# Summing the two halves of the paired gate tiles: moved from GpSimd arithmetic to accumulating DMAs, with the handshake to the Scalar engine rescaled

A Trainium2 kernel in raw Bass, reviewed for correctness before it was run.

## The reference

~~~python
import math
import jax, jax.numpy as jnp
from jax import lax
import numpy as np
D_MODEL = 2048
BATCH = 1
SEQ = 256
DEPTH = 1
BW = D_MODEL // 4
N_BRANCH = 3
HG_HEADS = 4
HG_DIM = BW // HG_HEADS
HG_CHUNK = 16
S5_GROUP = 16
S5_GROUPS = BW // S5_GROUP
S5_STATE = 64
DT_MIN = 0.001
DT_MAX = 0.1
SB_HEADS = 4
SB_DIM = BW // SB_HEADS
SB_BLOCK = 128
D_FF = 256 * ((8 * D_MODEL // 3 + 255) // 256)
CONV_W = 3
EPS = 1e-6
IN_COLS = 8 * BW + N_BRANCH * D_MODEL
kernel_name = "hybrid_hgrn2_s5_stickbreak_block"
def rms_norm(x, g):
    xf = x.astype(jnp.float32)
    y = xf * lax.rsqrt(jnp.mean(xf * xf, axis=-1, keepdims=True) + EPS)
    return (y * g.astype(jnp.float32)).astype(x.dtype)
def hgrn2_mixer(q, f_logit, i_in, g, lb, norm_g):
    f32 = jnp.float32
    B_, L_, _ = q.shape
    nc = L_ // HG_CHUNK
    lb = lb.astype(f32)
    logf = jnp.logaddexp(jnp.log(lb), jnp.log1p(-lb) + jax.nn.log_sigmoid(f_logit.astype(f32)))
    k = -jnp.expm1(logf)
    def to_chunks(t):
        return t.astype(f32).reshape(B_, nc, HG_CHUNK, HG_HEADS, HG_DIM).transpose(1, 0, 3, 2, 4)
    qc, kc, vc, lfc = to_chunks(q), to_chunks(k), to_chunks(i_in), to_chunks(logf)
    causal = jnp.tril(jnp.ones((HG_CHUNK, HG_CHUNK), dtype=bool))
    def step(S, inp):
        qb, kb, vb, lfb = inp
        b = jnp.cumsum(lfb, axis=2)
        diff = b[:, :, :, None, :] - b[:, :, None, :, :]
        decay = jnp.exp(jnp.where(causal[:, :, None], diff, -jnp.inf))
        scores = jnp.einsum('bhtd,bhsd,bhtsd->bhts', qb, kb, decay)
        o = scores @ vb + jnp.einsum('bhtd,bhde->bhte', qb * jnp.exp(b), S)
        b_last = b[:, :, -1:, :]
        S_new = jnp.exp(b_last[:, :, 0, :, None]) * S + jnp.einsum(
            'bhsd,bhse->bhde', kb * jnp.exp(b_last - b), vb)
        return S_new, o
    S0 = jnp.zeros((B_, HG_HEADS, HG_DIM, HG_DIM), f32)
    _, o = lax.scan(step, S0, (qc, kc, vc, lfc))
    o = o.transpose(1, 0, 3, 2, 4).reshape(B_, L_, HG_HEADS, HG_DIM)
    o = o * lax.rsqrt(jnp.mean(o * o, axis=-1, keepdims=True) + EPS)
    o = o.reshape(B_, L_, BW) * norm_g.astype(f32) * jax.nn.silu(g.astype(f32))
    return o.astype(q.dtype)
def s5_mixer(u, a_re, a_im, b_re, b_im, c_re, c_im, d_skip, log_dt, w_glu):
    f32 = jnp.float32
    B_, L_, _ = u.shape
    uf = u.astype(f32)
    ug = uf.reshape(B_, L_, S5_GROUPS, S5_GROUP)
    dt = jnp.exp(log_dt.astype(f32))[:, None]
    lr, li = a_re.astype(f32), a_im.astype(f32)
    mag = jnp.exp(lr * dt)
    ab_re, ab_im = mag * jnp.cos(li * dt), mag * jnp.sin(li * dt)
    den = lr * lr + li * li
    nr, ni = ab_re - 1.0, ab_im
    z_re = (nr * lr + ni * li) / den
    z_im = (ni * lr - nr * li) / den
    br, bi = b_re.astype(f32), b_im.astype(f32)
    bb_re = z_re[..., None] * br - z_im[..., None] * bi
    bb_im = z_re[..., None] * bi + z_im[..., None] * br
    bu_re = jnp.einsum('gnc,blgc->blgn', bb_re, ug)
    bu_im = jnp.einsum('gnc,blgc->blgn', bb_im, ug)
    a_sc_re = jnp.broadcast_to(ab_re, bu_re.shape)
    a_sc_im = jnp.broadcast_to(ab_im, bu_im.shape)
    def combine(e1, e2):
        a1r, a1i, b1r, b1i = e1
        a2r, a2i, b2r, b2i = e2
        return (a2r * a1r - a2i * a1i, a2r * a1i + a2i * a1r,
                a2r * b1r - a2i * b1i + b2r, a2r * b1i + a2i * b1r + b2i)
    _, _, xs_re, xs_im = lax.associative_scan(combine, (a_sc_re, a_sc_im, bu_re, bu_im), axis=1)
    y = (jnp.einsum('gcn,blgn->blgc', c_re.astype(f32), xs_re)
         - jnp.einsum('gcn,blgn->blgc', c_im.astype(f32), xs_im))
    y = y.reshape(B_, L_, BW) + d_skip.astype(f32) * uf
    a = jax.nn.gelu(y)
    hg = a @ w_glu.astype(f32)
    out = hg[..., :BW] * jax.nn.sigmoid(hg[..., BW:])
    return out.astype(u.dtype)
def stick_breaking_mixer(q, k, v, q_g, k_g):
    f32 = jnp.float32
    B_, L_, _ = q.shape
    def heads(t):
        return t.astype(f32).reshape(B_, L_, SB_HEADS, SB_DIM).transpose(0, 2, 1, 3)
    qh = rms_norm(heads(q), q_g)
    kh = rms_norm(heads(k), k_g)
    vh = heads(v)
    nb = L_ // SB_BLOCK
    scale = SB_DIM ** -0.5
    outs = []
    for i in range(nb):
        n = i + 1
        qb = qh[:, :, i * SB_BLOCK:(i + 1) * SB_BLOCK]
        kb = kh[:, :, :n * SB_BLOCK].reshape(B_, SB_HEADS, n, SB_BLOCK, SB_DIM)
        vb = vh[:, :, :n * SB_BLOCK].reshape(B_, SB_HEADS, n, SB_BLOCK, SB_DIM)
        q_pos = i * SB_BLOCK + jnp.arange(SB_BLOCK)
        k_pos = jnp.arange(n * SB_BLOCK).reshape(n, SB_BLOCK)
        mask = k_pos[None] < q_pos[:, None, None]
        z = jnp.einsum('bhqd,bhnkd->bhqnk', qb, kb) * scale
        log_keep = jnp.where(mask, jax.nn.log_sigmoid(-z), 0.0)
        within = lax.cumsum(log_keep, axis=4, reverse=True) - log_keep
        blk_tot = jnp.sum(log_keep, axis=4)
        later = lax.cumsum(blk_tot, axis=3, reverse=True) - blk_tot
        w = jnp.where(mask, jnp.exp(jax.nn.log_sigmoid(z) + within + later[..., None]), 0.0)
        outs.append(jnp.einsum('bhqnk,bhnkd->bhqd', w, vb))
    o = jnp.concatenate(outs, axis=2)
    o = o.transpose(0, 2, 1, 3).reshape(B_, L_, BW)
    return o.astype(q.dtype)
def causal_depthwise_conv(u, w):
    return lax.conv_general_dilated(
        u, w[:, None, :].astype(u.dtype), window_strides=(1,), padding=[(CONV_W - 1, 0)],
        dimension_numbers=('NWC', 'WIO', 'NWC'), feature_group_count=u.shape[-1])
def setup_inputs(seed: int = 0) -> dict:
    key = jax.random.key(seed)
    ks = jax.random.split(key, 24)
    f32 = jnp.float32
    nrm = lambda k, shape, s: jax.random.normal(k, shape, f32) * s
    gain = lambda k, shape: 1.0 + 0.02 * jax.random.normal(k, shape, f32)
    return {
        "x": nrm(ks[0], (BATCH, SEQ, D_MODEL), 1.0),
        "w_in": nrm(ks[1], (DEPTH, D_MODEL, IN_COLS), D_MODEL ** -0.5),
        "norm_mix_g": gain(ks[2], (DEPTH, D_MODEL)),
        "hg_lb_logits": nrm(ks[3], (DEPTH, BW), 0.1),
        "hg_norm_g": gain(ks[4], (DEPTH, BW)),
        "s5_a_re": -0.5 + nrm(ks[5], (DEPTH, S5_GROUPS, S5_STATE), 0.01),
        "s5_a_im": math.pi * jnp.arange(S5_STATE, dtype=f32) + nrm(ks[6], (DEPTH, S5_GROUPS, S5_STATE), 0.01),
        "s5_b_re": nrm(ks[7], (DEPTH, S5_GROUPS, S5_STATE, S5_GROUP), (2 * S5_GROUP) ** -0.5),
        "s5_b_im": nrm(ks[8], (DEPTH, S5_GROUPS, S5_STATE, S5_GROUP), (2 * S5_GROUP) ** -0.5),
        "s5_c_re": nrm(ks[9], (DEPTH, S5_GROUPS, S5_GROUP, S5_STATE), (2 * S5_STATE) ** -0.5),
        "s5_c_im": nrm(ks[10], (DEPTH, S5_GROUPS, S5_GROUP, S5_STATE), (2 * S5_STATE) ** -0.5),
        "s5_d": nrm(ks[11], (DEPTH, BW), 1.0),
        "s5_log_dt": jax.random.uniform(ks[12], (DEPTH, S5_GROUPS), f32, math.log(DT_MIN), math.log(DT_MAX)),
        "s5_w_glu": nrm(ks[13], (DEPTH, BW, 2 * BW), BW ** -0.5),
        "sb_q_g": gain(ks[14], (DEPTH, SB_DIM)),
        "sb_k_g": gain(ks[15], (DEPTH, SB_DIM)),
        "w_branch": nrm(ks[16], (DEPTH, N_BRANCH, BW, D_MODEL), BW ** -0.5),
        "w_out": nrm(ks[17], (DEPTH, D_MODEL, D_MODEL), D_MODEL ** -0.5),
        "norm_ffn_g": gain(ks[18], (DEPTH, D_MODEL)),
        "w_up": nrm(ks[19], (DEPTH, D_MODEL, 2 * D_FF), D_MODEL ** -0.5),
        "conv_w": nrm(ks[20], (DEPTH, CONV_W, 2 * D_FF), CONV_W ** -0.5),
        "w_down": nrm(ks[21], (DEPTH, D_FF, D_MODEL), D_FF ** -0.5),
    }
def reference(x, w_in, norm_mix_g, hg_lb_logits, hg_norm_g, s5_a_re, s5_a_im, s5_b_re, s5_b_im,
              s5_c_re, s5_c_im, s5_d, s5_log_dt, s5_w_glu, sb_q_g, sb_k_g, w_branch, w_out,
              norm_ffn_g, w_up, conv_w, w_down):
    lb_all = jnp.cumsum(jax.nn.softmax(hg_lb_logits.astype(jnp.float32), axis=0), axis=0)
    lb_all = lb_all - lb_all[0:1]
    split_at = [BW * i for i in range(1, 9)]
    for l in range(DEPTH):
        h = rms_norm(x, norm_mix_g[l])
        proj = h @ w_in[l]
        hq, hf, hi, hg, su, sq, sk, sv, gates = jnp.split(proj, split_at, axis=-1)
        o_a = hgrn2_mixer(hq, hf, hi, hg, lb_all[l], hg_norm_g[l])
        o_b = s5_mixer(su, s5_a_re[l], s5_a_im[l], s5_b_re[l], s5_b_im[l], s5_c_re[l], s5_c_im[l],
                       s5_d[l], s5_log_dt[l], s5_w_glu[l])
        o_c = stick_breaking_mixer(sq, sk, sv, sb_q_g[l], sb_k_g[l])
        gate = jax.nn.sigmoid(gates)
        merged = (gate[..., :D_MODEL] * (o_a @ w_branch[l, 0])
                  + gate[..., D_MODEL:2 * D_MODEL] * (o_b @ w_branch[l, 1])
                  + gate[..., 2 * D_MODEL:] * (o_c @ w_branch[l, 2]))
        x = x + merged @ w_out[l]
        hf2 = rms_norm(x, norm_ffn_g[l])
        up = causal_depthwise_conv(hf2 @ w_up[l], conv_w[l])
        x = x + (jax.nn.silu(up[..., :D_FF]) * up[..., D_FF:]) @ w_down[l]
    return x
_drawn_inputs = setup_inputs
def setup_inputs(seed=0):
    import zlib
    import numpy as np
    out = dict(_drawn_inputs(seed))
    spreads = {}
    factors = {'norm_mix_g': 3.145,
     'hg_norm_g': 8.0,
     's5_a_re': 64.0,
     's5_a_im': 45.656,
     's5_b_re': 64.0,
     's5_b_im': 63.28,
     's5_c_re': 63.4,
     's5_c_im': 64.0,
     's5_log_dt': 46.64,
     'sb_q_g': 24.622,
     'sb_k_g': 26.676,
     'norm_ffn_g': 11.202}
    for name, (base, spread) in spreads.items():
        noise = np.random.default_rng([zlib.crc32(name.encode()), seed]).standard_normal(out[name].shape)
        drawn = base * np.exp(spread * noise) if base else spread * noise
        out[name] = __import__('jax').numpy.asarray(drawn.astype(out[name].dtype))
    for name, factor in factors.items():
        out[name] = (out[name] * factor).astype(out[name].dtype)
    return out
~~~

## The kernel before

This version passed the check below.

Parts that the change does not touch are left out, as marked.

~~~python
import math
from contextlib import ExitStack
import concourse.bass as bass
from concourse import mybir
F32 = mybir.dt.float32
F32R = mybir.dt.float32r
I32 = mybir.dt.int32
U8 = mybir.dt.uint8
ALU = mybir.AluOpType
ACT = mybir.ActivationFunctionType
P = 128
HALF = P // 2
QUARTER = P // 4
D_MODEL = 2048
SEQ = 256
BW = D_MODEL // 4
HEADS = BW // P
D_FF = 256 * ((8 * D_MODEL // 3 + 255) // 256)
KT = D_MODEL // P
FT = D_FF // P
CT = BW // P
N_BRANCH = 3
S5_GROUPS, S5_STATE, S5_CH = 32, 64, 16
ST = S5_GROUPS * S5_STATE // P
EPS = 1e-6
LEVELS = 8
HG_F, HG_Q, HG_I, HG_G, S5_U, SB_Q, SB_K, SB_V = range(8)
RING = 4
PIECE = 8
BANKS = 4
DOWN_PIECES = [PIECE] * (FT // PIECE) + [FT % PIECE]
IN_TILES = 8 * CT + N_BRANCH * KT
NORM_T = 16
PLAIN_T = 2 * CT
GLU_TILES = 2 * CT
BR_TILES = N_BRANCH * KT
OUT_TILES = KT
UP_TILES = 2 * FT
DOWN_TILES = KT
GLU_T = NORM_T
BR_T = GLU_T + GLU_TILES
OUT_T = BR_T + BR_TILES
UP_T = OUT_T + OUT_TILES
DOWN_T = UP_T + UP_TILES
GLU_P = 2 * IN_TILES
BR_P = GLU_P + GLU_TILES // 2
OUT_P = BR_P + 2 * KT
UP_P = OUT_P + 2 * OUT_TILES
DOWN_P = UP_P + 2 * UP_TILES
assert all(x % RING == 0 for x in (GLU_P, BR_P, OUT_P, UP_P, DOWN_P, GLU_T, BR_T, OUT_T, UP_T, DOWN_T))
AT = {"norm1": 7, "s5_bT": 20, "hg_vT": 15, "hg_o": 30, "ss": 31, "sb_vT": 34, "qk_rb0": 35, "qk_rb1": 35, "hg_rb0": 39, "hg_rb1": 39,
      "z0": 37, "z1": 37, "within0": 41, "within1": 41, "sb_o": 44}
AT.update({f"lev{k}": 12 + 2 * k for k in range(LEVELS + 1)})
STATES_AT = (43, 46, 51, 54, 59, 62, 67, 70)
AT.update({f"bu{k}": STATES_AT[k - k % 2] for k in range(8)})
AT.update({f"s5_y{c}": STATES_AT[2 * c + 1] + 4 for c in range(4)})
KINDS = (["norm1", "s5_bT"] + [f"lev{k}" for k in range(LEVELS + 1)] + ["hg_vT", "hg_o", "ss", "sb_vT", "qk_rb0", "qk_rb1", "hg_rb0", "hg_rb1"]
         + ["z0", "within0", "z1", "within1", "sb_o"] + [f"bu{k}" for k in range(8)] + [f"s5_y{c}" for c in range(4)])
PRODUCTS = sorted(KINDS, key=lambda name: (AT[name], KINDS.index(name))) + ["norm2"]
M = {name: m for m, name in enumerate(PRODUCTS)}
PAIR_T = 44
TABLE_AT = [(20, 21, 22, 23), (23, 24, 28, 29), (34, 37, 38, 47), (50, 51, 58, 59)]
HEAD_PIECES = 2 * BANKS
HALF_PIECE = PIECE * P // 2
HEAD_LOADS = [("x", 0), ("f", 1, 0), ("f", 3, 0), ("x", 1), ("f", 1, 1), ("f", 3, 1), ("x", 2), ("w", 0, 1), ("x", 3), ("w", 1, 1),
              ("x", 4), ("x", 5), ("w", 2, 1), ("w", 3, 1), ("x", 6), ("x", 7)]
HEAD_LOADS_2 = [(0, 0), (2, 0), (0, 1), (2, 1)]
HEAD_SPLITS = [("f", 0, 0), ("x", 1), ("f", 1, 0), ("f", 2, 0), ("f", 3, 0), ("x", 2), ("f", 0, 1), ("x", 3), ("f", 1, 1), ("f", 2, 1), ("f", 3, 1),
               ("x", 4), ("x", 5), ("x", 6), ("x", 7), ("w", 0, 1), ("w", 1, 1), ("x", 8), ("x", 9), ("x", 10), ("x", 11), ("w", 2, 1), ("w", 3, 1),
               ("p", 4), ("x", 12), ("x", 13), ("x", 14), ("x", 15)]
HEAD_STEPS = [(5, 6, 7), (8,), (9,), (10, 11)]
WARM = 11
def split_chunks(n):
    return range(3 * (n - 11), KT if n == 15 else 3 * (n - 10))
MAGIC = 12582912.0
LN2 = math.log(2.0)
LN2_HI = 0.693359375
COARSE = 3072.0
TWO_PI = 6.283185307179586
TWO_PI_HI = 6.28125
BELOW_PI = 3.1415925
def layer(nc, xT, w_in, w_glu, w_br, w_out, w_up, w_down, norm_mix, norm_ffn, hg_gain, s5_small, s5_b, s5_c,
          s5_skip, sb_gain, conv, out):
    ctx = ExitStack()
    with ctx:
        def sb(name, shape, dt=F32, scope=None):
            return (scope or ctx).enter_context(nc.sbuf_tensor(name, shape, dt))
        raw = [sb(f"raw{s}", [P, PIECE * P]) for s in range(RING)]
        w_hi = [sb(f"w_hi{s}", [P, PIECE * P], F32R) for s in range(RING)]
        w_lo = [sb(f"w_lo{s}", [P, PIECE * P], F32R) for s in range(RING)]
        half = [sb(f"half{s}", [P, SEQ]) for s in range(2)]
        ones = sb("ones", [P, P], F32R)
        two_rows = sb("two_rows", [P, P], F32R)
# ... lines 94 to 152 left out
        def group(g):
            return proj0[:, g, :, :] if g < 5 else proj1[:, g - 5, :, :]
        def proj(n):
            return group(n // CT)[:, n % CT, :] if n < 8 * CT else gates[:, n - 8 * CT, :]
        def flat(x):
            return x.rearrange("p a b -> p (a b)")
        s5_b_in, s5_bb = proj1[:, 1, :, :], flat(proj1[:, 2, :, :])
        T = [tmp[:, i, :] for i in range(7)]
        T4 = [t.rearrange("p (c t) -> p c t", c=4) for t in T]
        NORM_V, NORM_Y, NORM_T1 = T[2][:, 0:3 * SEQ], T[4][:, 0:3 * SEQ], T[0][:, 0:3 * SEQ]
        NORM_HI, NORM_ROWS = softp_lo[:, 1024:1024 + 3 * SEQ], norm_rows[:, 0:3 * SEQ]
        T2 = [tmp[:, i, :].rearrange("p (s t) -> p s t", t=P) for i in range(7)]
        bank = [ctx.enter_context(nc.psum_tensor(f"bank{b}", [P, 512], F32)) for b in range(BANKS)]
        pair = [ctx.enter_context(nc.psum_tensor(f"pair{b}", [P, 1024], F32)) for b in range(2)]
# ... lines 167 to 171 left out
        def S(name):
            if name not in sems:
                sems[name] = ctx.enter_context(nc.semaphore(name))
# ... lines 175 to 261 left out
        def _(pe):
# ... lines 263 to 323 left out
            def level(k):
# ... lines 325 to 333 left out
                else:
                    pe.wait_ge(S("hg_factors"), 2 * k)
                    W = T4[4 + k % 2]
# ... lines 337 to 468 left out
            for n in range(BANKS, PLAIN_T):
# ... lines 470 to 473 left out
                mixers(n)
            for n in range(PLAIN_T, IN_TILES):
                if n < NORM_T + BANKS:
                    bank_free(n)
                else:
                    pe.wait_ge(tile_out, n - BANKS - NORM_T + 1)
                for h in range(2):
                    if n < PAIR_T:
                        mm = in_piece(n, h, a_raw if n < NORM_T else a_in)
                    else:
# ... lines 484 to 487 left out
            for m in range(CT):
                for i in range(2):
                    n = GLU_T + 2 * m + i
                    if 2 * m + i < BANKS:
                        pe.wait_ge(tile_out, IN_TILES - NORM_T - BANKS + 2 * m + i + 1)
                    else:
                        bank_free(n)
# ... lines 495 to 530 left out
            with pe.Fori(1, UP_TILES // BANKS) as i:
                up_body(i)
            def down_body(i, last):
                c = 0
                for j in range(BANKS):
                    bank_free(i * BANKS + (DOWN_T + j))
                    at = 0
                    for blocks in DOWN_PIECES:
                        if j == 0:
                            pe.wait_ge(S("act_lo"), at + blocks)
                        p = i * (BANKS * len(DOWN_PIECES)) + (DOWN_P + c)
                        if last and j == BANKS - 1:
                            mm = plain_piece(j, p, c, blocks, lambda k, part: act[:, at + k, part, :], at == 0, at + blocks == FT)
                        else:
                            mm = piece(j, p, c, range(blocks), lambda k: act[:, at + k, :, :], at == 0, at + blocks == FT)
                        mm.then_inc(piece_used, 1)
                        at += blocks
                        c += 1
            with pe.Fori(0, DOWN_TILES // BANKS - 1) as i:
                down_body(i, False)
            down_body(DOWN_TILES // BANKS - 1, True)
        HG_FF, HG_QQ, HG_II, HG_GG, UU, SQ, SK = (group(g) for g in (HG_F, HG_Q, HG_I, HG_G, S5_U, SB_Q, SB_K))
        NEAR = T[0][:, 512:768].rearrange("p (s t) -> p s t", t=QUARTER)
        Z = tmp[:, 0:2, :].rearrange("p a b -> p (a b)")[:, 0:1536]
        LOG1P = tmp[:, 2:4, :].rearrange("p a b -> p (a b)")[:, 0:1536]
        SOFTP = tmp[:, 4:6, :].rearrange("p a b -> p (a b)")[:, 0:1536]
        def halves(x, h):
            v = x.rearrange("p c (n r t) -> p (c n) r t", r=2, t=h)
            return v[:, :, 0, :], v[:, :, 1, :]
        def bc(x, shape):
            return x.broadcast_to(shape)
        def s5_tables(g):
            if g == 3:
                return T4[0], T4[1]
            return gates[:, KT + 8 * g + 8:KT + 8 * g + 12, :], gates[:, KT + 8 * g + 12:KT + 8 * g + 16, :]
        def s5_slice(k):
            return slice(2 * (k % 2), 2 * (k % 2) + 2)
        SIDX = {n: i for i, n in enumerate(("dt", "mag", "theta", "turns", "turns_lo", "r", "cos", "sin", "t1", "t2", "t3", "zr", "zi"))}
        def s5v(name):
            return s5_t[:, SIDX[name], :]
        @block.scalar
        def _(act_e):
            def hi(i, per, p0, blocks=PIECE):
                p, s = i * per + p0, p0 % RING
                act_e.wait_ge(raw_landed[s], i * (16 * per // RING) + 16 * (p0 // RING + 1))
                if not (isinstance(p, int) and p < RING):
                    act_e.wait_ge(piece_used, p - (RING - 1))
                act_e.activation(w_hi[s][:, 0:blocks * P], raw[s][:, 0:blocks * P], ACT.Copy).then_inc(hi_ready, 1)
            def copy_half(n, j, done, value):
                act_e.wait_ge(done, value)
                if not (isinstance(n, int) and n < 2):
                    act_e.wait_ge(tile_summed, n - 1)
                act_e.activation(half[j % 2][:, :], bank[j % BANKS][:, SEQ:2 * SEQ], ACT.Copy).then_inc(half_copied, 1)
            def run(name, out_, in_, func, **kw):
                link(act_e, act_e.activation(out_, in_, func, **kw), name)
            def rough_root(name, y, v):
                act_e.wait_ge(S(name + "_var"), 1)
                run(name + "_root", y, v, ACT.Ln)
                run(name + "_root", y, y, ACT.Exp, scale=-0.5)
            def out_tile(n):
                act_e.wait_ge(piece_used, 2 * n + 2)
                if n == 8 * CT:
                    act_e.wait_ge(S("a_in_lo"), KT)
                j = n - 8 * CT - KT
                if j == 0:
                    act_e.wait_ge(piece_used, 2 * NORM_T)
                if j > 0 and j % 8 == 0:
                    act_e.wait_ge(S("s5_x"), 4 * (j // 8))
                if n >= PAIR_T:
                    i = n - PAIR_T
                    if i >= 2:
                        act_e.wait_ge(S("gate_summed"), i - 1)
                    act_e.activation(half[i % 2][:, :], bank[n % BANKS][:, SEQ:2 * SEQ], ACT.Copy).then_inc(S("gate_half"), 1)
                    act_e.activation(proj(n), bank[n % BANKS][:, 0:SEQ], ACT.Copy).then_inc(tile_out, 1)
                    if i > 4 and i % 4 == 1:
                        gate_sigmoids(i // 4 - 1)
                    return
                act_e.activation(proj(n), bank[n % BANKS][:, 0:SEQ], ACT.Sigmoid if n >= 8 * CT else ACT.Copy).then_inc(tile_out, 1)
            def gate_sigmoids(g):
                act_e.wait_ge(S("gate_summed"), 4 * g + 4)
                j = PAIR_T + 4 * g - 8 * CT
                act_e.activation(gates[:, j:j + 4, :], gates[:, j:j + 4, :], ACT.Sigmoid).then_inc(S("gate_sig"), 1)
            def mixers(n):
                if n == 17:
                    act_e.wait_ge(S("late_landed"), 16 * 9)
                    c_im = s5_cT[:, 1, :, :, :].rearrange("p s a c -> p (s a c)")
                    run("s5_cT_signed", c_im, c_im, ACT.Copy, scale=-1.0)
                if n == AT["norm1"] + 1:
                    rough_root("norm1", root[:, :], var[:, :])
                if n == AT["s5_bT"] + 1:
                    wait_product(act_e, "s5_bT")
                    taken(act_e.activation(s5_bT[:, :, :, :].rearrange("p r c s -> p (r c s)"), product("s5_bT")[:, :], ACT.Copy), "s5_bT")
                if n == AT["lev0"] - 2:
                    group_ready(act_e, HG_F)
                    f = flat(HG_FF)
                    run("hg_abs", T[0], f, ACT.Abs)
                    run("hg_exp", T[0], T[0], ACT.Exp, scale=-1.0)
                    run("hg_ln", T[0], T[0], ACT.Ln, bias=1.0)
                if n == AT["lev0"]:
                    act_e.wait_ge(S("hg_sp"), 1)
                    run("hg_k", T[2], T[2], ACT.Exp, scale=-1.0)
                for k in range(1, LEVELS + 1):
                    if n == AT[f"lev{k}"]:
                        if k == 1:
                            act_e.wait_ge(S("hg_lf"), 1)
                            act_e.wait_ge(S("hg_ex0"), 1)
                        else:
                            act_e.wait_ge(S("hg_segments"), 2 * (k - 1))
                        if k > 2:
                            wait_product(act_e, f"lev{k - 2}")
                        W = halves(T4[4 + k % 2], 2 ** (k - 1))
                        act_e.activation(W[1], halves(T4[1], 2 ** (k - 1))[1], ACT.Exp).then_inc(S("hg_decay"), 1)
                        act_e.activation(W[0], halves(T4[3], 2 ** (k - 1))[0], ACT.Exp).then_inc(S("hg_decay"), 1)
                if n == 16:
                    act_e.wait_ge(S("s5_r"), 1)
                    run("s5_sin", s5v("sin"), s5v("r"), ACT.Sin)
                    run("s5_absr", s5v("t2"), s5v("r"), ACT.Abs)
                    run("s5_cos", s5v("cos"), s5v("t2"), ACT.Sin, scale=-1.0, bias=half_pi[:, 0:1])
                if n == AT["lev5"] + 3:
                    wait_taken(act_e, "lev5")
                    act_e.wait_ge(S("hg_levels"), LEVELS - 2)
                    for i in range(4):
                        rows = slice(i * QUARTER, (i + 1) * QUARTER)
                        act_e.activation(T2[6][rows, :, rows], NEAR[rows, :, :], ACT.Copy).then_inc(S("hg_within"), 1)
                if n == AT["hg_vT"] + 1:
                    wait_product(act_e, "hg_vT")
                    taken(act_e.activation(flat(HG_FF), product("hg_vT")[:, :], ACT.Copy), "hg_vT")
                if n == AT["hg_o"] + 1:
                    wait_product(act_e, "hg_o")
                    run("hg_o_out", flat(HG_II), product("hg_o")[:, :], ACT.Copy)
                    taken(act_e.activation(T[1], product("hg_o")[:, :], ACT.Square), "hg_o")
                    group_ready(act_e, HG_G)
                    run("hg_sig", T[5], flat(HG_GG), ACT.Sigmoid)
                if n == AT["ss"] - 1:
                    group_ready(act_e, SB_K)
                    wait_product(act_e, "lev8")
                    wait_taken(act_e, "lev8")
                    run("q_sq", T[3], flat(SQ), ACT.Square)
                    run("k_sq", T[4], flat(SK), ACT.Square)
                if n == AT["ss"] + 2:
                    act_e.wait_ge(S("norms_var"), 1)
                    run("norms_root", NORM_Y, NORM_V, ACT.Ln)
                    run("norms_root", NORM_Y, NORM_Y, ACT.Exp, scale=-0.5)
                if n == AT["ss"] + 4:
                    act_e.wait_ge(S("norms_rstd"), 1)
                    run("norm_hi", NORM_HI, NORM_Y, ACT.Copy)
                if n == AT["sb_vT"] + 1:
                    wait_product(act_e, "sb_vT")
                    taken(act_e.activation(flat(HG_QQ), product("sb_vT")[:, :], ACT.Copy), "sb_vT")
                if n == AT["z0"] + 1:
                    for hh in range(2):
# ... lines 682 to 711 left out
                    taken(act_e.activation(flat(HG_II), product("sb_o")[:, :], ACT.Copy), "sb_o")
                if n == AT["s5_y3"] + 2:
                    act_e.wait_ge(S("s5_y"), CT)
                    run("gelu_sq", T[0], flat(UU), ACT.Square)
                if n == AT["s5_y3"] + 3:
                    act_e.wait_ge(S("gelu_arg"), 2)
                    run("gelu_sig", T[0], T[0], ACT.Sigmoid, scale=1.5957691216057308)
                if n == AT["s5_y3"] + 4:
                    act_e.wait_ge(S("gelu"), 1)
                    run("glu_in_hi", glu_in[:, :, 0, :], UU, ACT.Copy)
                if n == AT["s5_y3"] + 1:
                    wait_product(act_e, "bu7")
                    act_e.wait_ge(S("s5_x"), 4 * CT)
                    act_e.wait_ge(S("hg_out"), HEADS)
                    wait_taken(act_e, "sb_o")
                    run("o_hi", o_hg[:, :, 0, :], HG_GG, ACT.Copy)
                    run("o_hi", o_sb[:, :, 0, :], HG_II, ACT.Copy)
                if 11 <= n < 16:
                    for k in split_chunks(n):
                        act_e.wait_ge(S("x_normed"), k // 4 + 1)
                        act_e.activation(a_in[:, k, 0, :], x_first[:, k, :], ACT.Copy, scale=gain_mix[:, k:k + 1]).then_inc(S("a_in_hi"), 1)
            act_e.dma_start(gain_mix[:, :], norm_mix).then_inc(S("gains_landed"), 16)
            for which in HEAD_LOADS_2:
                first_load(act_e, *which)
            act_e.wait_ge(S("ones"), 1)
            act_e.activation(root[:, 0:1], ones[:, 0:1].bitcast(F32), ACT.Copy)
            act_e.wait_ge(S("gains_landed"), 16)
            def a_raw_hi(c):
                act_e.wait_ge(S(f"x_part{c // 2}"), 16)
                act_e.activation(a_raw[:, c, 0, :], x_first[:, c, :], ACT.Copy, scale=gain_mix[:, c:c + 1]).then_inc(S("a_raw_hi"), 1)
            def w_first_hi(p, q):
                act_e.wait_ge(S(f"first_landed{p}_{q}"), 16)
                w = first_cols(q)
                act_e.activation(w_hi[p][:, w], raw[p][:, w], ACT.Copy).then_inc(S("w_first_hi"), 1)
            def w_half_hi(p, q):
                act_e.wait_ge(raw_landed[p], 16)
                w = slice(q * HALF_PIECE, (q + 1) * HALF_PIECE)
                act_e.activation(w_hi[p][:, w], raw[p][:, w], ACT.Copy).then_inc(hi_ready, 1)
            def square(q):
                act_e.activation(squares[q], x_first[:, 4 * q:4 * q + 4, :], ACT.Square).then_inc(S("x_sq"), 1)
            for kind, *which in HEAD_SPLITS:
                if kind == "x":
                    a_raw_hi(*which)
                elif kind == "f":
                    w_first_hi(*which)
                elif kind == "w":
                    w_half_hi(*which)
                else:
                    hi(0, RING, *which)
            for n, split in enumerate(HEAD_STEPS):
                for p in split:
                    hi(0, RING, p)
                copy_half(n, n, piece_used, BANKS + n + 1)
                square(n)
                mixers(n + 1)
            for n in range(BANKS, IN_TILES):
                for p in (2 * n + 4, 2 * n + 5):
                    hi(0, RING, p)
                if n == AT["z0"] + 1:
                    run("sb_ln", LOG1P, LOG1P, ACT.Ln, bias=1.0)
                if n < PLAIN_T:
                    copy_half(n, n, piece_used, 2 * n + 2)
                elif n >= NORM_T:
                    out_tile(n)
                mixers(n + 1)
            def glu_gate(m):
                act_e.wait_ge(tile_summed, GLU_T + 2 * m + 2)
                act_e.activation(HG_QQ[:, m, :], HG_QQ[:, m, :], ACT.Sigmoid).then_inc(S("glu_sig"), 1)
            def glu_split(m):
                act_e.wait_ge(S("glu_out"), m + 1)
                act_e.activation(o_s5[:, m, 0, :], HG_FF[:, m, :], ACT.Copy).then_inc(S("o_s5_hi"), 1)
            act_e.wait_ge(S("gate_summed"), IN_TILES - PAIR_T)
            for m in range(CT):
                copy_half(GLU_T + 2 * m, 2 * m, S("glu_first"), m + 1)
                copy_half(GLU_T + 2 * m + 1, 2 * m + 1, piece_used, GLU_P + m + 1)
                hi(0, RING, BR_P + m, PIECE if m % 2 == 0 else CT)
                glu_gate(m)
                if m == 0:
                    gate_sigmoids((IN_TILES - PAIR_T) // 4 - 1)
                if m:
                    glu_split(m - 1)
            glu_split(CT - 1)
            def merged_hi(u, j):
                act_e.wait_ge(S("merged"), u + 1)
                act_e.activation(a_in[:, u, 0, :], merged[:, j % 2, :], ACT.Copy).then_inc(S("merged_hi"), 1)
            def branches(i, last):
                for j in range(RING):
                    for b in range(3):
                        if b:
                            if last and j >= 2:
                                hi(0, RING, OUT_P + 2 * (j - 2) + b - 1)
                            else:
                                hi(i, 2 * RING, BR_P + 2 * (j + 2) + b - 1, PIECE if b == 1 else CT)
                    if not (isinstance(i, int) and i == 0 and j == 0):
                        merged_hi(i * RING + (j - 1), j - 1)
            branches(0, False)
            with act_e.Fori(1, KT // RING - 1) as i:
                branches(i, False)
            branches(KT // RING - 1, True)
            merged_hi(KT - 1, KT - 1)
            def outs(i, last):
                for j in range(BANKS):
                    for c in range(2):
                        if last and j >= 2:
                            hi(0, RING, UP_P + 2 * (j - 2) + c)
                        else:
                            hi(i, 2 * BANKS, OUT_P + 2 * (j + 2) + c)
                    copy_half(i * BANKS + (OUT_T + j), j, piece_used, i * (2 * BANKS) + (OUT_P + 2 * j + 2))
                    act_e.wait_ge(S("x1_ready"), i * BANKS + (j + 1))
                    t = i * BANKS + j
                    act_e.activation(h2[:, t, 0, :], x1[:, t, :], ACT.Copy, scale=gain_ffn[:, bass.ds(t, 1)]).then_inc(S("h2_hi"), 1)
            with act_e.Fori(0, OUT_TILES // BANKS - 1) as i:
                outs(i, False)
            outs(OUT_TILES // BANKS - 1, True)
            def ups(i, last):
                for j in range(BANKS):
                    first = isinstance(i, int) and i == 0
                    t = i * BANKS + j
                    if j % 2 == 1 and not (first and j < 3):
                        q = i * 2 + (j - 3) // 2
                        act_e.wait_ge(S("conv_done"), t - 1)
                        act_e.activation(silu[:, :], convd[:, (j - 3) % 4, :], ACT.Silu).then_inc(S("silu_done"), 1)
                    for c in range(2):
                        if last and j >= 2:
                            hi(0, RING, DOWN_P + 2 * (j - 2) + c)
                        else:
                            hi(i, 2 * BANKS, UP_P + 2 * (j + 2) + c)
                    if first and j == 1:
                        rough_root("norm2", root[:, :], var[:, :])
                    copy_half(i * BANKS + (UP_T + j), j, piece_used, i * (2 * BANKS) + (UP_P + 2 * j + 2))
                    if not (first and j == 0):
                        tap2_at(i, j - 1)
                    if j % 2 == 1 and not (first and j < 3):
                        hidden_hi(q, j)
            def tap2_at(i, j):
                t = i * BANKS + j
                act_e.wait_ge(S("up_scaled"), t + 1)
                if not (isinstance(i, int) and t < 4):
                    act_e.wait_ge(S("act_lo"), i * 2 + (j // 2 - 1))
                act_e.activation(convd[:, j % 4, :], padded[:, j % 2, 2:], ACT.Copy, scale=taps[:, t, 2:3]).then_inc(S("tap2"), 1)
            def hidden_hi(q, j):
                act_e.wait_ge(S("hidden"), q + 1)
                act_e.activation(act[:, q, 0, :], convd[:, (j - 2) % 4, :], ACT.Copy).then_inc(S("act_hi"), 1)
# ... lines 855 to 875 left out
        def _(ve):
# ... lines 877 to 885 left out
            def scaled_tile(n):
                ve.wait_ge(piece_used, 2 * n + 2)
                ve.tensor_tensor(proj(n), bank[n % BANKS][:, 0:SEQ], rstd[:, :], ALU.mult).then_inc(tile_summed, 1)
            def scale_group(g):
                ve.wait_ge(tile_summed, CT * (g + 1))
                ve.tensor_tensor(group(g), group(g), bc(rstd[:, :].unsqueeze(1), [P, CT, SEQ]), ALU.mult).then_inc(S("group_scaled"), 1)
            def add_halves(n, j, dest):
                ve.wait_ge(half_copied, n + 1 - halfless(n))
                ve.tensor_tensor(dest, bank[j % BANKS][:, 0:SEQ], half[j % 2][:, :], ALU.add).then_inc(tile_summed, 1)
            def tt(name, out_, a, b, op):
                link(ve, ve.tensor_tensor(out_, a, b, op), name)
# ... lines 897 to 996 left out
            def mixers(n):
# ... lines 998 to 1055 left out
                for k in range(1, LEVELS + 1):
                    if n == AT[f"lev{k}"]:
                        W = halves(T4[4 + k % 2], 2 ** (k - 1))
# ... lines 1059 to 1262 left out
            for n, split in enumerate(HEAD_STEPS):
                for p in split:
                    lo(0, RING, p)
                add_halves(n, n, proj(n))
                mixers(n + 1)
            for n in range(BANKS, IN_TILES):
                for p in (2 * n + 4, 2 * n + 5):
                    lo(0, RING, p)
                if n < PLAIN_T:
                    add_halves(n, n, proj(n))
                elif n < NORM_T:
                    scaled_tile(n)
# ... lines 1275 to 1292 left out
            def gate_product(i, j, b):
# ... lines 1294 to 1297 left out
                ve.tensor_tensor(gated[:, t % 6, :], bank[t % BANKS][:, 0:SEQ], gates[:, i * (3 * RING) + t, :], ALU.mult)\
                    .then_inc(tile_summed, 1)
            ve.wait_ge(tile_out, IN_TILES - NORM_T)
            ve.wait_ge(S("gate_sig"), (IN_TILES - PAIR_T) // 4)
            def branches(i, last):
                first = isinstance(i, int) and i == 0
# ... lines 1304 to 1363 left out
                            lo(0, RING, DOWN_P + 2 * (j - 2) + c)
                        else:
                            lo(i, 2 * BANKS, UP_P + 2 * (j + 2) + c)
                    if first and j == 1:
                        mean("norm2", var[:, :], SEQ)
                        ve.nop().then_inc(S("norm2_var"), 1)
                        token_norm("norm2")
                    if not (first and j < 2):
                        ve.wait_ge(S("up_scaled"), i * BANKS + (j - 1))
                    add_halves(i * BANKS + (UP_T + j), j, sum_u[:, j % 2, :])
                    if pair_due:
                        hidden(q, j)
                    if not (first and j == 0):
                        conv(i, j - 1)
                    if pair_due:
                        hidden_lo(q, j)
            ups(0, False)
            with ve.Fori(1, UP_TILES // BANKS - 1) as i:
                ups(i, False)
            ups(UP_TILES // BANKS - 1, True)
            conv(UP_TILES // BANKS, -1)
            hidden(FT - 1, 1)
            hidden_lo(FT - 1, 1)
            def downs(i, last):
                n_p = len(DOWN_PIECES)
                for j in range(BANKS):
                    for c in range(n_p):
                        p = j * n_p + RING + c
                        if not last or p < BANKS * n_p:
                            lo(i, BANKS * n_p, DOWN_P + p, DOWN_PIECES[p % n_p])
                    t = i * BANKS + j
                    if last and j == BANKS - 1:
                        ve.wait_ge(piece_used, DOWN_P + n_p * DOWN_TILES)
                        ve.tensor_tensor(x1[:, t, :], bank[j][:, 0:SEQ], x1[:, t, :], ALU.add).then_inc(S("y_ready"), 1)
                        continue
                    add_halves(i * BANKS + (DOWN_T + j), j, convd[:, j, :])
                    ve.wait_ge(tile_summed, i * BANKS + (DOWN_T + j + 1))
                    ve.tensor_tensor(x1[:, t, :], x1[:, t, :], convd[:, j, :], ALU.add).then_inc(S("y_ready"), 1)
            with ve.Fori(0, DOWN_TILES // BANKS - 1) as i:
                downs(i, False)
            downs(DOWN_TILES // BANKS - 1, True)
        @block.gpsimd
        def _(pool):
            def tt(name, out_, a, b, op):
                link(pool, pool.tensor_tensor(out_, a, b, op), name)
            link(pool, pool.memset(ones[:, :].bitcast(F32), 1.0), "ones")
            link(pool, pool.memset(s5_cT[:, :, :, :, :], 0.0), "s5_zero")
            link(pool, pool.memset(T[3], 0.0), "hg_ex0")
            ints = T[4].bitcast(I32)
            for c, (step, mult) in enumerate(((1, -1), (1, 0), (0, 1), (0, 1))):
                link(pool, pool.iota(ints[:, c * P:(c + 1) * P], [[step, P]], base=0, channel_multiplier=mult), "iota")
            link(pool, pool.iota(T[5][:, 0:SEQ].bitcast(I32), [[1, SEQ]], base=0, channel_multiplier=0), "time_i")
            link(pool, pool.tensor_copy(time_f[:, :], T[5][:, 0:SEQ].bitcast(I32)), "time_f")
            pool.wait_ge(S("x_part7"), 16)
            pool.dma_start(s5_in[:, :, :], s5_small).then_inc(S("s5_landed"), 16)
            pool.wait_ge(S("x_sq_sum"), 5)
            for rows, cols in ((slice(HALF, P), slice(0, HALF)), (slice(QUARTER, HALF), slice(0, QUARTER)),
                               (slice(HALF + QUARTER, P), slice(HALF, HALF + QUARTER))):
                link(pool, pool.memset(T2[6][rows, :, cols], 0.0), "hg_zero")
            link(pool, pool.memset(s5_bb, 0.0), "s5_zero")
            pool.dma_start(s5_b_in[:, 0:2, :], s5_b).then_inc(S("s5_b_landed"), 16)
            for r in range(2):
                for g in range(2):
                    pool.dma_start(s5_cT[64 * g:64 * g + 64, r, :, g, :], s5_c[64 * g:64 * g + 64, r, :, :]).then_inc(S("late_landed"), 16)
            for dst, src in ((gain_ffn, norm_ffn), (gain_hg, hg_gain), (gain_sb, sb_gain), (skip_s5, s5_skip)):
                pool.dma_start(dst[:, :], src).then_inc(S("late_landed"), 16)
            pool.dma_start(taps[:, :, :], conv).then_inc(S("late_landed"), 16)
            for n in range(PAIR_T, IN_TILES):
                i = n - PAIR_T
                pool.wait_ge(S("gate_half"), i + 1)
                pool.wait_ge(tile_out, n - NORM_T + 1)
                pool.tensor_tensor(proj(n), proj(n), half[i % 2][:, :], ALU.add).then_inc(S("gate_summed"), 1)
            pool.wait_ge(S("o_split"), 2)
            pool.wait_ge(S("o_s5_lo"), CT)
            def merge(i):
                if not isinstance(i, int):
                    pool.wait_ge(S("x1_landed"), i * 16)
                tiles = slice(i * RING, (i + 1) * RING) if isinstance(i, int) else bass.ds(i * RING, RING)
                pool.dma_start(x1[:, tiles, :], xT[:, tiles, :]).then_inc(S("x1_landed"), 16)
                for j in range(RING):
                    u = i * RING + j
                    if not (isinstance(i, int) and i == 0 and j < 2):
                        pool.wait_ge(S("merged_lo"), i * RING + (j - 1))
                    m = merged[:, j % 2, :]
                    pool.wait_ge(tile_summed, i * (3 * RING) + (BR_T + 3 * j + 2))
                    pool.tensor_tensor(m, gated[:, (3 * j) % 6, :], gated[:, (3 * j + 1) % 6, :], ALU.add).then_inc(S("merged2"), 1)
                    pool.wait_ge(S("merged2"), u + 1)
                    pool.wait_ge(tile_summed, i * (3 * RING) + (BR_T + 3 * j + 3))
                    pool.tensor_tensor(m, m, gated[:, (3 * j + 2) % 6, :], ALU.add).then_inc(S("merged"), 1)
            merge(0)
            with pool.Fori(1, KT // RING) as i:
                merge(i)
            pool.wait_ge(S("x1_ready"), 1)
            link(pool, pool.tensor_tensor(root[:, :], x1[:, 0, :], x1[:, 0, :], ALU.mult), "x1_sq_sum")
            with pool.Fori(1, KT) as i:
                pool.wait_ge(S("x1_ready"), i + 1)
                pool.tensor_tensor(silu[:, :], x1[:, i, :], x1[:, i, :], ALU.mult).then_inc(S("x1_sq"), 1)
                pool.wait_ge(S("x1_sq"), i)
                pool.tensor_tensor(root[:, :], root[:, :], silu[:, :], ALU.add).then_inc(S("x1_sq_sum"), 1)
                pool.wait_ge(S("x1_sq_sum"), i + 1)
            link(pool, pool.memset(padded[:, :, 0:2], 0.0), "pad_zero")
            pool.wait_ge(S("norm2_rstd"), 1)
            def up_scale(i):
                for j in range(2):
                    t = i * 2 + j
                    pool.wait_ge(tile_summed, i * 2 + (UP_T + j + 1))
                    if not isinstance(i, int):
                        pool.wait_ge(S("conv_done"), t - 1)
                    pool.tensor_tensor(padded[:, j, 2:], sum_u[:, j, :], rstd[:, :], ALU.mult).then_inc(S("up_scaled"), 1)
            up_scale(0)
            with pool.Fori(1, UP_TILES // 2) as i:
                up_scale(i)
            with pool.Fori(0, DOWN_TILES // BANKS - 1) as i:
                pool.wait_ge(S("y_ready"), i * BANKS + BANKS)
                pool.dma_start(out[i, :, :, :], x1[:, bass.ds(i * BANKS, BANKS), :]).then_inc(S("stored"), 16)
            pool.wait_ge(S("stored"), 16 * (DOWN_TILES // BANKS - 1))
def kernel(**inputs):
    import numpy as np
    import concourse.bacc as bacc
    from concourse.bass_utils import run_bass_kernel_spmd
    a = {k: np.asarray(v) for k, v in inputs.items()}
    width = PIECE * P
    def tiles(w, cols):
        return w.reshape(-1, P, w.shape[1] // P, P).transpose(2, 1, 0, 3)[cols]
    def pieces(w, cols):
        t = tiles(w, cols)
        return np.ascontiguousarray(t.reshape(len(cols), P, 2, width).transpose(0, 2, 1, 3).reshape(-1, P, width))
    def columns(v):
        return np.ascontiguousarray(v.reshape(-1, P).T)
    order = [1, 0, 2, 3, 4, 5, 6, 7]
    in_cols = [CT * g + c for g in order for c in range(CT)]
    in_cols += [8 * CT + KT * b + j for j in range(KT) for b in (0, 2, 1)]
    up_cols = [h * FT + t for t in range(FT) for h in range(2)]
    glu = tiles(a["s5_w_glu"][0], [h * CT + c for c in range(CT) for h in range(2)])
    w_branch = np.stack([tiles(a["w_branch"][0, b], list(range(KT))) for b in (0, 2, 1)], 2)
    def states(v):
        v = v.reshape((ST, P) + v.shape[2:])
        return v.transpose((1, 0) + tuple(range(2, v.ndim)))
    arrays = {
        "xT": a["x"][0].reshape(SEQ, KT, P).transpose(2, 1, 0),
        "w_in": pieces(a["w_in"][0], in_cols),
        "w_glu": glu.reshape(CT, 2, P, CT * P).transpose(0, 2, 1, 3).reshape(CT, P, width),
        "w_br": w_branch.reshape(KT, P, N_BRANCH * CT * P),
# ... lines 1507 to 1522 left out
    for name, v in arrays.items():
        arrays[name] = v = np.ascontiguousarray(v)
        args.append(nc.dram_tensor(name, v.shape, mybir.dt.from_np(v.dtype), kind="ExternalInput").ap())
    args.append(nc.dram_tensor("out", (KT // BANKS, P, BANKS, SEQ), F32, kind="ExternalOutput").ap())
# ... lines 1527 to 1531 left out
~~~

## The change

Tiles 44 to 79 of the input projection leave PSUM as two halves, and the second half has to be added to the first in `gates` before the sigmoid. The change takes that add off the GpSimd cores and gives it to an accumulating DMA from `half[i % 2]` into `proj(n)`, issued from the GpSimd queue, which is the queue that supports accumulation. A DMA raises its semaphore by 16, so every wait on `gate_summed` is multiplied by 16. The Scalar engine still uses these waits to reuse `half` and to start the sigmoids.

~~~diff
--- before.py
+++ after.py
@@ -598,17 +598,17 @@
                     act_e.wait_ge(S("s5_x"), 4 * (j // 8))
                 if n >= PAIR_T:
                     i = n - PAIR_T
                     if i >= 2:
-                        act_e.wait_ge(S("gate_summed"), i - 1)
+                        act_e.wait_ge(S("gate_summed"), 16 * (i - 1))
                     act_e.activation(half[i % 2][:, :], bank[n % BANKS][:, SEQ:2 * SEQ], ACT.Copy).then_inc(S("gate_half"), 1)
                     act_e.activation(proj(n), bank[n % BANKS][:, 0:SEQ], ACT.Copy).then_inc(tile_out, 1)
                     if i > 4 and i % 4 == 1:
                         gate_sigmoids(i // 4 - 1)
                     return
                 act_e.activation(proj(n), bank[n % BANKS][:, 0:SEQ], ACT.Sigmoid if n >= 8 * CT else ACT.Copy).then_inc(tile_out, 1)
             def gate_sigmoids(g):
-                act_e.wait_ge(S("gate_summed"), 4 * g + 4)
+                act_e.wait_ge(S("gate_summed"), 16 * (4 * g + 4))
                 j = PAIR_T + 4 * g - 8 * CT
                 act_e.activation(gates[:, j:j + 4, :], gates[:, j:j + 4, :], ACT.Sigmoid).then_inc(S("gate_sig"), 1)
             def mixers(n):
                 if n == 17:
@@ -779,9 +779,9 @@
                 act_e.activation(HG_QQ[:, m, :], HG_QQ[:, m, :], ACT.Sigmoid).then_inc(S("glu_sig"), 1)
             def glu_split(m):
                 act_e.wait_ge(S("glu_out"), m + 1)
                 act_e.activation(o_s5[:, m, 0, :], HG_FF[:, m, :], ACT.Copy).then_inc(S("o_s5_hi"), 1)
-            act_e.wait_ge(S("gate_summed"), IN_TILES - PAIR_T)
+            act_e.wait_ge(S("gate_summed"), 16 * (IN_TILES - PAIR_T))
             for m in range(CT):
                 copy_half(GLU_T + 2 * m, 2 * m, S("glu_first"), m + 1)
                 copy_half(GLU_T + 2 * m + 1, 2 * m + 1, piece_used, GLU_P + m + 1)
                 hi(0, RING, BR_P + m, PIECE if m % 2 == 0 else CT)
@@ -1431,9 +1431,9 @@
             for n in range(PAIR_T, IN_TILES):
                 i = n - PAIR_T
                 pool.wait_ge(S("gate_half"), i + 1)
                 pool.wait_ge(tile_out, n - NORM_T + 1)
-                pool.tensor_tensor(proj(n), proj(n), half[i % 2][:, :], ALU.add).then_inc(S("gate_summed"), 1)
+                pool.dma_start(proj(n), half[i % 2][:, :], accum_op=ALU.add).then_inc(S("gate_summed"), 16)
             pool.wait_ge(S("o_split"), 2)
             pool.wait_ge(S("o_s5_lo"), CT)
             def merge(i):
                 if not isinstance(i, int):
~~~

## The check

The check is the build for the chip, then a run in the instruction-level simulator with its race detector on. The run must end, and the outputs must be finite and agree with the reference within bounds. The ways it can end:

A. it passes
B. a data race: two accesses to the same memory (SBUF, PSUM or DRAM) that nothing orders, a PSUM bank conflict among them
C. a semaphore race: a wait that different increments can meet, or an increment or clear that is not ordered with a wait and can change what the wait sees
D. deadlock or hang: instructions wait on each other for ever, whether the build finds the cycle, the simulator stops, or the run times out
E. NaN or inf turns up in an output or on the way
F. wrong values: finite, but they differ from the reference by more than the check allows
G. a read of memory that was never written or still holds another tile's data, or an access out of bounds
H. the build refuses the kernel: no space, an operand or instruction that the hardware rules do not allow, or a check of the builder such as low-precision accumulation
I. the chip stops the program with an error

## The review, before the run

**Scope.** `IN_TILES` is 8·4 + 3·16 = 80 and `PAIR_T` is 44, so there are 36 trips. The pool loop now issues 36 DMAs that all raise `gate_summed`, ending at 576.

**Inputs of each DMA.** For trip i, the Scalar engine copies the bank's upper half to `half[i % 2]` (`gate_half`) and the lower half to `proj(n)` (`tile_out`). Pool waits for `gate_half` ≥ i+1 and `tile_out` ≥ n−NORM_T+1 before it issues. Both increments sit on the producing activations, so source and destination are written before the DMA starts. Safe.

**Destinations.** Each DMA accumulates into its own row `gates[:, n - 32, :]`, so no two accumulates touch the same bytes. Safe.

**Operands.** Both sides are [128, 256], contiguous in a partition and in SBUF. `half` is F32 by the default of `sb`; the allocation of `gates` is not shown, but its uses fit F32, so no cast is expected. Accumulation is issued from gpsimd, the software path that allows it. PSUM is not an operand. One fp32 add gives the same value as before.

**Counts.** The old waits i−1, 4g+4 and 36 became 16(i−1), 16(4g+4) and 576. The arithmetic agrees, and no wait asks for more than can arrive. The issue of DMA i depends only on the Scalar engine's trip i, which needs DMAs 0 to i−2, so there is no cycle.

**What a count of `gate_summed` means.** This deserves the least trust. Before, the adds raised the semaphore by one each from one engine's instruction stream, so count k meant adds 0 to k−1 were done. Now nothing in the pool loop waits for DMA i−1 before DMA i is issued. The two waits there are on `gate_half` and `tile_out`, neither of which follows from DMA i−1's completion.

Take i = 2:
- The Scalar engine waits for `gate_summed` ≥ 16 and then overwrites `half[0]`, which DMA 0 reads.
- Trips 0 and 1 have no wait on `gate_summed`, so `gate_half` reaches 2 and `tile_out` advances with DMA 0 still unfinished.
- Pool may therefore have DMA 0 and DMA 1 in flight together.
- Each posts 16 separate increments, one per DMA engine. Ten from DMA 0 and six from DMA 1 satisfy the wait while part of `half[0]` is still unread.

The same holds at every later i: the wait for 16(i−1) means to cover DMA i−2, but DMA i−1 may already be posting. `gate_sigmoids(0)`, called at i = 5, waits for 64 while DMAs 4 and 5 may be posting, so it does not prove that rows 12 to 15, those of DMAs 0 to 3, are summed either. Only the wait for 576 is unambiguous.

The Trainium skill's "DMA: Bandwidth & Descriptors" page names this case: two in-flight DMAs on one semaphore let a later one's early completions fill the count, so each in-flight slot needs its own semaphore. Sharing the GpSimd queue does not make a partial count mean the earlier DMA.

**How the rest of the kernel treats this.** `raw_landed[s]`, `x_part{c}` and `first_landed{p}_{q}` are separate per slot or part. `late_landed` is waited for at its full 16·9. `merge` runs `pool.wait_ge(S("x1_landed"), i * 16)` before the next load, although the loads write disjoint tiles; that wait keeps counts unambiguous. The new loop has no such guard. Two semaphores chosen by i % 2 would cure the reuse waits, since DMA i is issued only after the wait covering DMA i−2; the sigmoid waits would then need both.

**First symptom.** The early reuse of `half` is also a latent data race, but the ambiguous wait itself is what the detector should report first. Values may well come out right in a run where the DMAs happen not to overlap, so wrong numbers are unlikely to be first.

A 10%, B 8%, C 74%, D 1%, E 1%, F 2%, G 1%, H 3%, I 0%.
Forecast: C.

## The result

The version failed with a semaphore race.

~~~text
SemaphoreRace: Activation (I-6648) waits for semaphore $200 gate_summed >= 16, which can be met by Pool (I-10285) (incremented it to 16) and also by Pool (I-10288) (incremented it to 32): on hardware the wait may pass after either.
~~~

## The repair

A later version passed the same check. Against the failing version:

~~~diff
--- before.py
+++ after.py
@@ -593,27 +593,28 @@
                     act_e.wait_ge(S("a_in_lo"), KT)
                 j = n - 8 * CT - KT
                 if j == 0:
                     act_e.wait_ge(piece_used, 2 * NORM_T)
                 if j > 0 and j % 8 == 0:
                     act_e.wait_ge(S("s5_x"), 4 * (j // 8))
                 if n >= PAIR_T:
                     i = n - PAIR_T
                     if i >= 2:
-                        act_e.wait_ge(S("gate_summed"), 16 * (i - 1))
+                        act_e.wait_ge(S(f"gate_summed{i % 2}"), 16 * (i // 2))
                     act_e.activation(half[i % 2][:, :], bank[n % BANKS][:, SEQ:2 * SEQ], ACT.Copy).then_inc(S("gate_half"), 1)
                     act_e.activation(proj(n), bank[n % BANKS][:, 0:SEQ], ACT.Copy).then_inc(tile_out, 1)
                     if i > 4 and i % 4 == 1:
                         gate_sigmoids(i // 4 - 1)
                     return
                 act_e.activation(proj(n), bank[n % BANKS][:, 0:SEQ], ACT.Sigmoid if n >= 8 * CT else ACT.Copy).then_inc(tile_out, 1)
             def gate_sigmoids(g):
-                act_e.wait_ge(S("gate_summed"), 16 * (4 * g + 4))
+                for h in range(2):
+                    act_e.wait_ge(S(f"gate_summed{h}"), 16 * (2 * g + 2))
                 j = PAIR_T + 4 * g - 8 * CT
                 act_e.activation(gates[:, j:j + 4, :], gates[:, j:j + 4, :], ACT.Sigmoid).then_inc(S("gate_sig"), 1)
             def mixers(n):
                 if n == 17:
                     act_e.wait_ge(S("late_landed"), 16 * 9)
                     c_im = s5_cT[:, 1, :, :, :].rearrange("p s a c -> p (s a c)")
                     run("s5_cT_signed", c_im, c_im, ACT.Copy, scale=-1.0)
                 if n == AT["norm1"] + 1:
                     rough_root("norm1", root[:, :], var[:, :])
@@ -774,19 +775,20 @@
                 elif n >= NORM_T:
                     out_tile(n)
                 mixers(n + 1)
             def glu_gate(m):
                 act_e.wait_ge(tile_summed, GLU_T + 2 * m + 2)
                 act_e.activation(HG_QQ[:, m, :], HG_QQ[:, m, :], ACT.Sigmoid).then_inc(S("glu_sig"), 1)
             def glu_split(m):
                 act_e.wait_ge(S("glu_out"), m + 1)
                 act_e.activation(o_s5[:, m, 0, :], HG_FF[:, m, :], ACT.Copy).then_inc(S("o_s5_hi"), 1)
-            act_e.wait_ge(S("gate_summed"), 16 * (IN_TILES - PAIR_T))
+            for h in range(2):
+                act_e.wait_ge(S(f"gate_summed{h}"), 8 * (IN_TILES - PAIR_T))
             for m in range(CT):
                 copy_half(GLU_T + 2 * m, 2 * m, S("glu_first"), m + 1)
                 copy_half(GLU_T + 2 * m + 1, 2 * m + 1, piece_used, GLU_P + m + 1)
                 hi(0, RING, BR_P + m, PIECE if m % 2 == 0 else CT)
                 glu_gate(m)
                 if m == 0:
                     gate_sigmoids((IN_TILES - PAIR_T) // 4 - 1)
                 if m:
                     glu_split(m - 1)
@@ -1426,19 +1428,19 @@
                 for g in range(2):
                     pool.dma_start(s5_cT[64 * g:64 * g + 64, r, :, g, :], s5_c[64 * g:64 * g + 64, r, :, :]).then_inc(S("late_landed"), 16)
             for dst, src in ((gain_ffn, norm_ffn), (gain_hg, hg_gain), (gain_sb, sb_gain), (skip_s5, s5_skip)):
                 pool.dma_start(dst[:, :], src).then_inc(S("late_landed"), 16)
             pool.dma_start(taps[:, :, :], conv).then_inc(S("late_landed"), 16)
             for n in range(PAIR_T, IN_TILES):
                 i = n - PAIR_T
                 pool.wait_ge(S("gate_half"), i + 1)
                 pool.wait_ge(tile_out, n - NORM_T + 1)
-                pool.dma_start(proj(n), half[i % 2][:, :], accum_op=ALU.add).then_inc(S("gate_summed"), 16)
+                pool.dma_start(proj(n), half[i % 2][:, :], accum_op=ALU.add).then_inc(S(f"gate_summed{i % 2}"), 16)
             pool.wait_ge(S("o_split"), 2)
             pool.wait_ge(S("o_s5_lo"), CT)
             def merge(i):
                 if not isinstance(i, int):
                     pool.wait_ge(S("x1_landed"), i * 16)
                 tiles = slice(i * RING, (i + 1) * RING) if isinstance(i, int) else bass.ds(i * RING, RING)
                 pool.dma_start(x1[:, tiles, :], xT[:, tiles, :]).then_inc(S("x1_landed"), 16)
                 for j in range(RING):
                     u = i * RING + j
~~~

## Which parts matter

Each of these was run through the same check:

- only the part of the repair at lines 602 to 602 (from `act_e.wait_ge(S("gate_summed"), 16 * (i - 1))`) of the failing version: deadlocked ("DeadlockException: Deadlock detected! / simulate(): machine quiescent with 58 timeline(s) still parked — deadlock: /   core 0 I-10290: parked on SemWait { wait: SyncWait { sync_type: semaphore, id: 199, ant_name: Some("gate_half"), wait_mode: sem_ge_imm, wait_value: Some(3), wait_reg: None }, receive_overhead_ns: 8 }")
- only the part of the repair at lines 1435 to 1435 (from `pool.dma_start(proj(n), half[i % 2][:, :], accum_op=ALU.add).then_inc(`) of the failing version: deadlocked ("DeadlockException: Deadlock detected! / simulate(): machine quiescent with 58 timeline(s) still parked — deadlock: /   core 0 I-10290: parked on SemWait { wait: SyncWait { sync_type: semaphore, id: 199, ant_name: Some("gate_half"), wait_mode: sem_ge_imm, wait_value: Some(3), wait_reg: None }, receive_overhead_ns: 8 }")
- the repair without its part at lines 602 to 602 (from `act_e.wait_ge(S("gate_summed"), 16 * (i - 1))`) of the failing version: deadlocked ("DeadlockException: Deadlock detected! / simulate(): machine quiescent with 58 timeline(s) still parked — deadlock: /   core 0 I-10300: parked on SemWait { wait: SyncWait { sync_type: semaphore, id: 199, ant_name: Some("gate_half"), wait_mode: sem_ge_imm, wait_value: Some(3), wait_reg: None }, receive_overhead_ns: 8 }")
- the repair without its part at lines 610 to 610 (from `act_e.wait_ge(S("gate_summed"), 16 * (4 * g + 4))`) of the failing version: deadlocked ("DeadlockException: Deadlock detected! / simulate(): machine quiescent with 44 timeline(s) still parked — deadlock: /   core 0 I-10303: parked on SemWait { wait: SyncWait { sync_type: semaphore, id: 199, ant_name: Some("gate_half"), wait_mode: sem_ge_imm, wait_value: Some(7), wait_reg: None }, receive_overhead_ns: 8 }")
- the repair without its part at lines 783 to 783 (from `act_e.wait_ge(S("gate_summed"), 16 * (IN_TILES - PAIR_T))`) of the failing version: deadlocked ("DeadlockException: Deadlock detected! / simulate(): machine quiescent with 9 timeline(s) still parked — deadlock: /   core 0 I-10402: parked on SemWait { wait: SyncWait { sync_type: semaphore, id: 151, ant_name: Some("o_s5_lo"), wait_mode: sem_ge_imm, wait_value: Some(4), wait_reg: None }, receive_overhead_ns: 8 }")
- the repair without its part at lines 1435 to 1435 (from `pool.dma_start(proj(n), half[i % 2][:, :], accum_op=ALU.add).then_inc(`) of the failing version: deadlocked ("DeadlockException: Deadlock detected! / simulate(): machine quiescent with 58 timeline(s) still parked — deadlock: /   core 0 I-10300: parked on SemWait { wait: SyncWait { sync_type: semaphore, id: 199, ant_name: Some("gate_half"), wait_mode: sem_ge_imm, wait_value: Some(3), wait_reg: None }, receive_overhead_ns: 8 }")

## Why

**The fault.** The line at fault is `pool.dma_start(proj(n), half[i % 2][:, :], accum_op=ALU.add).then_inc(S("gate_summed"), 16)`, together with the Scalar wait `act_e.wait_ge(S("gate_summed"), 16 * (i - 1))`. Before the change, the adds were instructions of one engine raising the semaphore by one each, and that version passed. After it, several DMAs raise one semaphore, and Pool issues each without waiting for the one before.

**How the message arises.** The only wait for 16 on `gate_summed` is the trip wait at i = 2, since the sigmoid waits start at 64 and the last wait is for 576. In the Scalar program:
- Trips 0 and 1 have no wait on `gate_summed`, so both their `gate_half` and `tile_out` increments can be posted.
- Pool's waits for `gate_half` ≥ 1 and ≥ 2 then let DMA 0 and DMA 1 both be issued. Neither waits for the other.
- DMA 2 needs `gate_half` ≥ 3, which the Scalar engine posts only after the wait for 16. So the candidates are exactly DMAs 0 and 1.

These are the two increments in the message, "to 16" and "to 32". The wait is meant to prove that DMA 0 has finished with `half[0]`. DMA 1 could meet it instead, and the next activation overwrites `half[0]`. The later trip waits have the same form: they mean DMA i−2, while DMA i−1 may be in flight.

**The repair.** DMAs go to `gate_summed0` or `gate_summed1` by `i % 2`, and trip i waits for `16 * (i // 2)` on its own parity.
- DMA i is issued after `gate_half` ≥ i+1. That increment follows the wait proving that every earlier DMA of its parity is done.
- So each semaphore has at most one DMA in flight, and the count has one meaning. This cures the order; it does not merely silence the detector.
- The final waits are `8 * 36` = 288 = 18 · 16 on each semaphore, which is every DMA of that parity.
- In the loop, `gate_sigmoids(g)` runs at i = 4g + 5 and waits for 16(2g + 2) on both. Trips 4g + 4 and 4g + 5 have already waited for those values, so by reading these waits add nothing. Removing them was not run.

**The runs of parts.** All six deadlock because the old and new semaphore names are mixed.
- Edit 602 alone: the Scalar engine waits at trip 2 for `gate_summed0`, which no DMA raises. Edit 1435 alone, or the repair without 602: it waits there for `gate_summed`, which is no longer raised. The repair without 1435 is as 602 alone. In Scalar code this wait comes before the third `gate_half` increment, and Pool's wait for `gate_half` ≥ 3 comes before its third DMA. Pool waits for the Scalar engine, which waits for an increment that does not exist.
- Without 610, the Scalar engine has posted `gate_half` six times (trips 0 to 5) when `gate_sigmoids(0)` waits for `gate_summed` ≥ 64. Pool then parks on `gate_half` ≥ 7 at trip 6.
- Without 783, all 36 Pool trips finish. The Scalar engine stops before its GLU loop at the wait for 576, and Pool parks on `o_s5_lo` ≥ 4 after its loop.

So all four edits are needed as one renaming. These runs do not test which of the old waits were ambiguous in themselves.

**Unrelated.** The accumulating DMA, its operands and its destinations are the same in the passing version.

**Not settled.** The check names only the first wait. Whether the old sigmoid waits would be reported too, or whether the early reuse of `half` would be reported as a data race, is not shown. A Pool wait for `16 * i` before each DMA on the single semaphore would also make counts unambiguous by reading, but was not run.

## On a chip

Yes, by the Trainium skill's "DMA: Bandwidth & Descriptors" page: each of the DMA engines posts its own increment, and two DMAs in flight on one semaphore were seen on trn2 to let a wait pass early. Here the Scalar engine could then overwrite `half` while an accumulate still reads it, giving wrong gate rows with no error. This rests on that page and the code; no run on a chip is shown.

## The review in hindsight

The review forecast C and named the mechanism and the exact place. The deciding step was asking what a count still means after the change: "nothing in the pool loop waits for DMA i−1 before DMA i is issued". It then worked out i = 2, where the wait for 16 can be met by DMA 0 or DMA 1, which is the pair the tool reports.

Checking the arithmetic of the scaled waits first, and finding it right, did not end the search; correct totals were kept apart from unambiguous ones. The remedy it sketched, two semaphores by i % 2 with the sigmoid waits on both, is the one that passed. No run shows a real flaw. Its remark that values may come out right in a given run remains untested, because the check stopped at the semaphore race.

## What to carry to other kernels

When an engine instruction is replaced by a DMA, multiplying the waits by 16 is not enough: check at every wait how many DMAs on that semaphore can be in flight. For each wait on a partial count, check that no DMA beyond the ones the count is meant to cover can be in flight on the same semaphore before that wait has passed, unless its issuer had already waited for the ones the count covers, as `merge` does with `x1_landed`. Give each in-flight slot its own semaphore, and move every wait and increment to the new names together, since in the runs here each one of the four edits left out hung the kernel.
